# A change to a kernel

A Trainium2 kernel in Tile for eight cores. Each change is traced through the code before it is run; then its result is given, and at the end why.

## The inputs

From the reference program:

~~~python
D_MODEL = 1024
BATCH = 1
SEQ = 256
DEPTH = 2
CTX_LEN = 256
GRID_W = 64
N_DIFF_HEADS = 4
DIFF_HEAD_DIM = 64
DIFF_V_DIM = 2 * DIFF_HEAD_DIM
DIFF_WIDTH = N_DIFF_HEADS * DIFF_V_DIM
ROPE_FREQS = DIFF_HEAD_DIM // 4
ROPE_THETA = 10000.0
Q_BLOCK = 128
POOL_WINDOWS = (2, 4, 8, 16)
N_POOL_GROUPS = len(POOL_WINDOWS)
POOL_GROUP_DIM = D_MODEL // 8
POOL_WIDTH = N_POOL_GROUPS * POOL_GROUP_DIM
MIX_WIDTH = DIFF_WIDTH + POOL_WIDTH
MIX_IN_WIDTH = 3 * DIFF_WIDTH + POOL_WIDTH
CONV_WIDTH = 31
CONV_CH = D_MODEL
D_FF = 2816
N_MOD = 9
N_EVEN = (DEPTH + 1) // 2
N_ODD = DEPTH // 2
ALPHA = (2.0 * DEPTH) ** 0.25
BETA = (8.0 * DEPTH) ** -0.25
FFN_HALF = 0.5
LN_EPS = 1e-5
kernel_name = 'hybrid_diffattn_pool_conformer_dit'
_first_inputs = setup_float32
~~~

The reference program's inputs, by name, type and shape, before any split over the cores:

~~~text
x: bfloat16 [1, 256, 1024]
c: bfloat16 [1, 1024]
ctx: bfloat16 [1, 256, 1024]
c_ctx: bfloat16 [1024]
w_ada: bfloat16 [2, 1024, 9216]
b_ada: bfloat16 [2, 9216]
ln_g: bfloat16 [2, 3, 1024]
ln_b: bfloat16 [2, 3, 1024]
w_ffn_in: bfloat16 [2, 2, 1024, 5632]
w_ffn_out: bfloat16 [2, 2, 2816, 1024]
w_mix_in: bfloat16 [1, 1024, 2048]
w_mix_out: bfloat16 [1, 1024, 1024]
lam_q1: bfloat16 [1, 64]
lam_k1: bfloat16 [1, 64]
lam_q2: bfloat16 [1, 64]
lam_k2: bfloat16 [1, 64]
subln_g: bfloat16 [1, 128]
w_pool: bfloat16 [1, 4, 128, 128]
pool_scale: bfloat16 [1, 512]
w_c1: bfloat16 [1, 1024, 2048]
b_c1: bfloat16 [1, 2048]
w_dw: bfloat16 [1, 31, 1024]
b_dw: bfloat16 [1, 1024]
conv_ln_g: bfloat16 [1, 1024]
conv_ln_b: bfloat16 [1, 1024]
w_c2: bfloat16 [1, 1024, 1024]
b_c2: bfloat16 [1, 1024]
~~~

## The kernel

This version passes the check below. Parts that the changes do not touch are left out, as marked.

~~~python
import math
from contextlib import ExitStack
import ml_dtypes
import numpy as np
import concourse.bass as bass
from concourse import mybir
F32 = mybir.dt.float32
I32 = mybir.dt.int32
BF = mybir.dt.bfloat16
ALU = mybir.AluOpType
AF = mybir.ActivationFunctionType
AX = mybir.AxisListType
G8 = [list(range(8))]
ALPHA = math.sqrt(2.0)
EPS = 1e-5
LAM0 = 0.8 - 0.6
RM, RB, RC = 1594946432.0, -2.2533779, 2.28256796
def input_shard_spec():
    return {"w_ffn_out": (None, None, ("core_a", "core_b", "hbm"), None)}
def _rope_tables():
    t = np.arange(256)
    pos = np.stack([t // 64, t % 64]).astype(np.float32)
    inv = (np.float32(10000.0) ** (-np.arange(16, dtype=np.float32) / np.float32(16))).astype(np.float32)
    p = np.arange(128)
    axis, pair, f = (p // 32) % 2, (p // 16) % 2, p % 16
    ang = pos[axis] * inv[f][:, None]
    rot = np.zeros((128, 128), np.float32)
    src = np.where(pair == 0, p + 16, p - 16)
    rot[src, p] = np.where(pair == 0, -1.0, 1.0)
    return np.cos(ang).astype(np.float32), np.sin(ang).astype(np.float32), rot
def _pool_bands():
    out = np.zeros((8, 2, 128, 128), np.float32)
    for r in range(8):
        win, half = (2, 4, 8, 16)[r % 4], r // 4
        for c in range(128):
            pos = half * 128 + c
            lo, hi = max(pos - win // 2, 0), min(pos - win // 2 + win, 256)
            col = np.zeros(256, np.float32)
            col[lo:hi] = 1.0 / (hi - lo)
            col[pos] -= 1.0
            out[r, :, :, c] = col.reshape(2, 128)
    return out
def kernel(tc, ins, outs):
# ... lines 44 to 51 left out
    ET = mybir.EngineType
    with ExitStack() as es:
        sb = es.enter_context(tc.sbuf_pool(name="sb", bufs=1))
        wk = es.enter_context(tc.sbuf_pool(name="wk", bufs=2))
        pm = es.enter_context(tc.psum_pool(name="pm", bufs=3))
        py = es.enter_context(tc.psum_pool(name="py", bufs=2))
        pz = es.enter_context(tc.psum_pool(name="pz", bufs=2))
        pst = es.enter_context(tc.psum_pool(name="pst", bufs=1))
        def T(shape, dt, name):
            return sb.tile(shape, dt, name=name)
        def PS(shape, dt=F32, name="mm"):
            return pm.tile(shape, dt, name=name, tag="mm")
        def bc(ap, n):
            return ap.unsqueeze(2).to_broadcast([ap.shape[0], ap.shape[1], n])
        def bk(ap, k):
            return ap.unsqueeze(1).to_broadcast([ap.shape[0], k, ap.shape[1]])
        def mrg(ap):
            return ap.rearrange("p k c t -> p k (c t)")
        V, A, PE = nc.vector, nc.scalar, nc.tensor
# ... lines 71 to 74 left out
        evs = [[T([128, 9, 4, 16], BF, f"ev{i}_{h}") for h in range(2)] for i in range(4)]
        a2as = [[T([128, 8, 4, 16], BF, f"a2a{i}_{h}") for h in range(2)] for i in range(4)]
        rsr = [T([128, 8, 16], F32, f"rsr{i}") for i in range(4)]
# ... lines 78 to 86 left out
        def sem():
            nsem[0] += 1
            return cc.sems[nsem[0] - 1]
        def allgather(dst, src, pat):
            s = sem()
            inc = cc.remote_dma_broadcast_einops(dst, src, remote_sem=s, repeat=pat)
            cc.wait_inc(s, inc, acquire=[dst])
        def alltoall(dst, src, pat):
            s = sem()
            inc = cc.remote_dma_broadcast_einops(dst, src, remote_sem=s, rearrange=pat)
            cc.wait_inc(s, inc, acquire=[dst])
        def ek(i, k):
            return evs[i][k // 4][:, 0:8, k % 4, :]
        def ekx(i, k):
            return evs[i][k // 4][:, :, k % 4, :]
        def put_shift(i, b):
            for h in range(2):
                V.tensor_copy(out=evs[i][h][:, 8], in_=bc(b[:, 4 * h:4 * h + 4], 16))
# ... lines 105 to 109 left out
        stB = T([128, 128], BF, "stB")
# ... lines 111 to 114 left out
        A.dma_start(out=mats[:], in_=c_mats[:])
        A.dma_start(out=stC[0:8, :], in_=ins["c"][:, :].rearrange("o (r f) -> (o r) f", f=128))
        A.dma_start(out=stC[8:16, :], in_=ins["c_ctx"][:].rearrange("(r f) -> r f", f=128))
        A.preload_act_table(AF.Silu)
        adA = wk.tile([128, 8, 1152], BF, name="adA", tag="ada", bufs=1)
        ad0, ad1a, ad1b = adA[:, :, 0:256], adA[:, :, 256:640], adA[:, :, 640:1152]
        xcs = wk.tile([128, 2, 2, 1024], BF, name="xcs", tag="big8", bufs=1)
        xs, cs = xcs[:, 0], xcs[:, 1]
        ada, ba = ins["w_ada"], ins["b_ada"]
        def ada_src(l, off, n):
            return ada[l].rearrange("(k p) n -> p k n", p=128)[:, :, bass.ds(pid * n + off, n)]
        def dma(out, in_, after=None):
            d = nc.sync.dma_start(out=out, in_=in_)
            if after is not None:
                tc.add_manual_dep(d.ins, after.ins.name,
                                  mybir.DependencyInfo(mybir.DependencyClass.Sync, mybir.DependencyReason.DATA),
                                  reason="release this group of loads")
            return d
        dma(xs[:, 0], ins["x"][0, 0:128, :])
        for kk in range(0, 8, 4):
            dma(ad0[:, kk:kk + 4, :], ada_src(0, 0, 256)[:, kk:kk + 4])
        def ba_rows(st, r, l, off, n):
            dma(st[r:r + n, :], ba[l, bass.ds(pid * n * 128 + off, n * 128)].rearrange("(r f) -> r f", f=128))
# ... lines 138 to 140 left out
        class Ffn:
            def __init__(self, l, i):
                self.w1 = wk.tile([128, 8, 2, 352], BF, name="w1", tag="w1", bufs=3)
                self.w2 = wk.tile([128, 3, 1024], BF, name="w2", tag="w2", bufs=3)
                self.src = ins["w_ffn_in"][l, i].rearrange("(k p) (g n) -> p k g n", p=128, g=2)[:, :, :, bass.ds(pid * 352, 352)]
                self.so = ins["w_ffn_out"][l, i]
            def load1(self, kk, g, after=None):
                dma(self.w1[:, kk:kk + 4, g, :], self.src[:, kk:kk + 4, g, :], after)
            def load2(self, after=None, j0=0, j1=3):
                if j0 < min(j1, 2):
                    dma(self.w2[:, j0:min(j1, 2), :], self.so[128 * j0:128 * min(j1, 2), :].rearrange("(j p) n -> p j n", p=128), after)
                    after = None
                if j1 == 3:
                    dma(self.w2[0:96, 2, :], self.so[256:352, :], after)
            def load(self, after=None):
                for i, (kk, g) in enumerate(((0, 0), (4, 0), (0, 1), (4, 1))):
                    self.load1(kk, g, after if i == 0 else None)
                self.load2()
        W = [Ffn(0, 0)]
        W[0].load1(0, 0)
        W[0].load1(4, 0)
        ident = mats[:, 0, :]
# ... lines 163 to 168 left out
        def warm(n):
            ps = PS([128, 512])
            for _ in range(n):
                PE.matmul(ps[:], lhsT=junk[:, 0:128], rhs=junk[:], start=True, stop=True)
        def rsqrt(rs, v, tmp):
            y, h = tmp
            V.tensor_scalar(out=y.bitcast(I32), in0=v.bitcast(I32), scalar1=-0.5, scalar2=RM, op0=ALU.mult, op1=ALU.add)
            yield
            V.tensor_tensor(out=h, in0=y, in1=y, op=ALU.mult)
            yield
            V.tensor_tensor(out=h, in0=h, in1=v, op=ALU.mult)
            yield
            yield V.scalar_tensor_tensor(out=h, in0=h, scalar=RB, in1=h, op0=ALU.add, op1=ALU.mult)
            Norm.rs_op[0] = V.scalar_tensor_tensor(out=rs, in0=h, scalar=RC, in1=y, op0=ALU.add, op1=ALU.mult)
# ... lines 183 to 192 left out
        class ModVec:
            def __init__(self, adw, ntile, bias, dst, pool=None):
                self.adw, self.n, self.bias, self.dst = adw, ntile, bias, dst
                self.ps = (pool or pm).tile([128, ntile, 2], F32, name="mod", tag="z" if pool else "mm")
            def mm(self, lo, hi):
                for t in range(lo, hi):
                    for k in range(8):
                        PE.matmul(self.ps[:, t, :], lhsT=self.adw[:, k, t * 128:(t + 1) * 128], rhs=silc[:, :, k],
                                  start=(k == 0), stop=(k == 7))
            def send(self):
                loc = wk.tile([128, self.n, 2], F32, name="mloc", tag=f"mloc{self.n}", bufs=1)
                r = V.tensor_tensor(out=loc[:], in0=self.ps[:], in1=bc(self.bias, 2), op=ALU.add)
                allgather(self.dst[:].rearrange("p (r t) s -> p r t s", r=8), loc[:], "R p t s -> S p R t s")
                return r
        def modvec(adw, ntile, bias, dst):
            mod = ModVec(adw, ntile, bias, dst)
            mod.mm(0, ntile)
            return mod.send()
        s0 = T([128, 8, 2], F32, "s0")
        def to_T(src, a, hi=None, lo=None):
            ps = [pool.tile([128, 4, 128], BF, name="xT", tag=tag) for pool, tag in (lo or (pm, "mm"), hi or (py, "y"))]
            for k in range(8):
                PE.transpose(ps[k // 4][:, k % 4, :], src[:, a, k * 128:(k + 1) * 128], ident)
            return ps
        def mod_in(xt, s):
            hm = wk.tile([128, 8, 128], BF, name="hm", tag="hm", bufs=4)
            for k in range(4):
                V.tensor_scalar(out=hm[:, k, :], in0=xt[0][:, k, :], scalar1=s0[:, k, s:s + 1], scalar2=m0[:, k, s:s + 1],
                                op0=ALU.mult, op1=ALU.add)
            for k in range(4, 8):
                A.activation(hm[:, k, :], xt[1][:, k - 4, :], AF.Identity, bias=m0[:, k, s:s + 1], scale=s0[:, k, s:s + 1])
            return hm
        def own_resid(xt, name, hs=(0, 1), h=None):
            if h is None:
                h = T([128, 8, 16], F32, name)
            for i in hs:
                V.tensor_scalar(out=h[:, 4 * i:4 * i + 4], in0=xt[i][:, :, bass.ds(pidv * 16, 16)], scalar1=ALPHA, scalar2=None, op0=ALU.mult)
            return h
        gt = T([128, 5, 8], F32, "gt")
        def gate(idx, src_ap, mul):
            V.tensor_scalar(out=gt[:, idx, :], in0=src_ap, scalar1=mul, scalar2=None, op0=ALU.mult)
            return gt[:, idx, :]
        class Chunk:
            def __init__(self, rhs, w, recv, rs=None, shift=False):
                self.rhs, self.w, self.recv, self.rs, self.shift = rhs, w, recv, rs, shift
            def g_mm(self, j, gu, ks=range(8)):
                m = 96 if j == 2 else 128
                if j == 0 and gu == 0 and 0 in ks:
                    self.a = wk.tile([128, 3, 128], BF, name="act", tag="act")
                    self.ps = {}
                if gu == 0 and 0 in ks:
                    self.ps[j] = PS([128, 2, 144 if self.shift else 128])
                for k in ks:
                    PE.matmul(self.ps[j][0:m, gu, :], lhsT=self.w.w1[:, k, gu, j * 128:j * 128 + m], rhs=self.rhs(k),
                              start=(gu == 0 and k == 0), stop=(k == 7), skip_group_check=True)
            def silu(self, j):
# ... lines 249 to 251 left out
                self.sl[j] = wk.tile([128, 128], F32, name="sl", tag="sl", bufs=3)
# ... lines 253 to 255 left out
                if self.shift:
                    if j == 0:
                        self.w.bias = wk.tile([128, 3, 2], F32, name="bw", tag="bw")
                    V.tensor_copy(out=self.w.bias[0:m, j, :], in_=self.ps[j][0:m, :, 128])
                self.sc[j] = wk.tile([128, 2, 128], F32, name="sc", tag="sc", bufs=3)
                V.tensor_tensor(out=self.sc[j][0:m], in0=self.ps[j][0:m, :, 0:128], in1=bk(self.rs[0:m], 2), op=ALU.mult)
                A.activation(self.sl[j][0:m, :], self.sc[j][0:m, 0, :], AF.Silu, bias=self.w.bias[0:m, j, 0:1])
            def mul(self, j):
                m = 96 if j == 2 else 128
                if self.rs is None:
                    V.tensor_tensor(out=self.a[0:m, j, :], in0=self.sl[j][0:m, :], in1=self.ps[j][0:m, 1, :], op=ALU.mult)
                else:
                    V.scalar_tensor_tensor(out=self.a[0:m, j, :], in0=self.sc[j][0:m, 1, :], scalar=self.w.bias[0:m, j, 1:2],
                                           in1=self.sl[j][0:m, :], op0=ALU.add, op1=ALU.mult)
            def mm1x(self, j):
                for ks in (range(4), range(4, 8)):
                    for gu in range(2):
                        self.g_mm(j, gu, ks)
            def mm1(self, j, mul=True):
                self.mm1x(j)
                self.silu(j)
                if mul:
                    self.mul(j)
            def mm2(self, js, ds=range(8)):
                if 0 in js and 0 in ds:
                    self.ys = [py.tile([128, 4, 128], F32, name="y", tag="y") for _ in range(2)]
                for j in js:
                    for d in ds:
                        m = 96 if j == 2 else 128
                        self.end = PE.matmul(self.ys[d // 4][:, d % 4, :], lhsT=self.w.w2[0:m, j, d * 128:(d + 1) * 128], rhs=self.a[0:m, j, :],
                                             start=(j == 0 and d % 4 == 0), stop=(j == 2), skip_group_check=True)
            def send(self, mid=None):
                s = sem()
                inc = 0
                for hh in range(2):
                    if hh == 1 and mid is not None:
                        mid()
                    part = wk.tile([128, 8, 4, 16], BF, name="part", tag=f"part{hh}")
                    self.sent = A.copy(out=part[:], in_=self.ys[hh][:].rearrange("p k (s t) -> p s k t", s=8))
                    inc += cc.remote_dma_broadcast_einops(self.recv[hh][:], part[:], remote_sem=s, rearrange="R p S k t -> S p R k t")
                cc.wait_inc(s, inc, acquire=[t[:] for t in self.recv])
            def fold_mm(self):
                self.zt = pz.tile([128, 8, 16], F32, name="z", tag="z")
                for h in range(2):
                    for r in range(8):
                        PE.matmul(self.zt[:, 4 * h:4 * h + 4, :].rearrange("p k t -> p (k t)"), lhsT=ident,
                                  rhs=self.recv[h][:, r].rearrange("p k t -> p (k t)"), start=(r == 0), stop=(r == 7))
            def fold_vec(self, g, hres, hook=None):
                self.ln = Norm(self.zt[:], 16, g, hres, hook)
        class Norm:
            rs_op = [None]
            def __init__(self, y, n, g=None, hres=None, hook=None):
                self.n = n
                self.zbq = wk.tile([128, 8, 2, n], BF, name="zbq", tag=f"zbq{n}")
# ... lines 310 to 315 left out
                t = wk.tile([128, 8, n], F32, name="zt", tag=f"zt{n}")
                z = wk.tile([128, 8, n], F32, name="zs", tag=f"zs{n}")
# ... lines 318 to 324 left out
            def stats(self):
                n = self.n
                self.st = pst.tile([128, 2, n], F32, name="st", tag="st")
                for k in range(8):
                    PE.matmul(self.st[:].rearrange("p i t -> p (i t)"), lhsT=ones[:], rhs=self.zbq[:, k].rearrange("p i t -> p (i t)"),
                              start=(k == 0), stop=(k == 7))
            def center(self):
                n = self.n
                q = wk.tile([128, 4, n], F32, name="nq", tag=f"nq{n}", bufs=4)
                self.q = [q[:, i, :] for i in range(4)]
                self.rs = self.q[1]
                self.zc = wk.tile([128, 8, n], F32, name="zc", tag=f"zc{n}", bufs=4 if n == 16 else 1)
            def mu(self):
                V.tensor_copy(out=self.q[3], in_=self.st[:, 0, :])
            def mu2(self):
                V.tensor_tensor(out=self.q[2], in0=self.q[3], in1=self.q[3], op=ALU.mult)
            def var(self):
                V.scalar_tensor_tensor(out=self.q[0], in0=self.st[:, 1, :], scalar=EPS, in1=self.q[2], op0=ALU.add, op1=ALU.subtract)
            def sub(self):
                V.tensor_tensor(out=self.zc[:], in0=self.z, in1=bk(self.st[:, 0, :], 8), op=ALU.subtract)
            def norm(self, g, hooks=()):
# ... lines 346 to 349 left out
                self.zg = wk.tile([128, 8, n], F32, name="zg", tag=f"zg{n}", bufs=2 if n == 16 else 1)
# ... lines 351 to 354 left out
                for i, _ in enumerate(rsqrt(self.rs, self.q[0], self.q[2:4])):
                    if i == 1:
                        V.tensor_tensor(out=self.zg[:], in0=self.zc[:], in1=bc(g, n), op=ALU.mult)
                    if i in hooks:
                        hooks[i]()
            def out(self, o, b, then=(None, None)):
                hs = (slice(0, 4), slice(4, 8))
                for h in hs:
                    V.tensor_tensor(out=self.zg[:, h], in0=self.zg[:, h], in1=bk(self.rs, 4), op=ALU.mult)
                if self.last is not None:
                    self.last()
                for h, f in zip(hs, then):
                    self.done = V.tensor_tensor(out=o[:, h], in0=self.zg[:, h], in1=bc(b[:, h], self.n), op=ALU.add)
                    if f is not None:
                        f()
            def again(self, o, g, b, eng):
                n = self.n
                eng.tensor_tensor(out=self.zc[:], in0=self.zc[:], in1=bc(g, n), op=ALU.mult)
                eng.tensor_tensor(out=self.zc[:], in0=self.zc[:], in1=bk(self.rs, 8), op=ALU.mult)
                eng.tensor_tensor(out=o, in0=self.zc[:], in1=bc(b, n), op=ALU.add)
            def send_early(self, gb, ev, rsd, hooks=()):
                hooks = dict(hooks)
                run = lambda k: hooks[k]() if k in hooks else None
                hm = wk.tile([128, 8, self.n], BF, name="hmo", tag=f"hmo{self.n}")
                self.center()
                gain = lambda h: V.tensor_tensor(out=hm[:, 4 * h:4 * h + 4], in0=self.zc[:, 4 * h:4 * h + 4], in1=bc(gb[0][:, 4 * h:4 * h + 4], self.n), op=ALU.mult)
                self.sub()
                self.mu()
                for h, f in enumerate((self.mu2, self.var)):
                    self.sent = gain(h)
                    allgather(ev[h][:, 0:8], hm[:, 4 * h:4 * h + 4], "R p k t -> S p R k t")
                    if h == 0:
                        run("z")
                    f()
                run("g")
                for i, _ in enumerate(rsqrt(self.rs, self.q[0], self.q[2:4])):
                    run(i)
                self.done = self.rs_op[0]
                return lambda: allgather(rsd[:], self.rs, "R p t -> S p R t")
            def send(self, gb, ev, hooks=()):
                hm = wk.tile([128, 8, self.n], BF, name="hmo", tag=f"hmo{self.n}")
                self.norm(gb[0][:], hooks)
                self.out(hm[:], gb[1][:])
                def go():
                    s, inc = sem(), 0
                    for h in range(2):
                        inc += cc.remote_dma_broadcast_einops(ev[h][:, 0:8], hm[:, 4 * h:4 * h + 4, :], remote_sem=s, repeat="R p k t -> S p R k t")
                    cc.wait_inc(s, inc, acquire=[ev[h][:, 0:8] for h in range(2)])
                return go
        nv = [0]
        def vec8():
            nv[0] += 1
            return T([128, 8], F32, f"v8_{nv[0]}")
# ... lines 408 to 411 left out
        V.tensor_copy(out=vG[:], in_=psG[:, 0:5])
# ... lines 413 to 421 left out
        for kk in range(0, 8, 4):
            dma(ad1a[:, kk:kk + 4, :], ada_src(0, 2048, 384)[:, kk:kk + 4])
        dma(cs[:, 0], ins["ctx"][0, 0:128, :])
        wmi = T([128, 8, 4, 128], BF, "wmi")
        rope = T([128, 2, 256], F32, "rope")
# ... lines 427 to 439 left out
        V.tensor_scalar(out=s0[:], in0=m0[:, 8:16, :], scalar1=1.0, scalar2=None, op0=ALU.add)
# ... lines 441 to 446 left out
        for gu in range(2):
# ... lines 448 to 455 left out
        srcm = ins["w_mix_in"][0].rearrange("(k p) (g n) -> p k g n", p=128, g=4)[:, :, :, bass.ds(hd * 128, 128)]
        def mod_affine(li, shift, scale):
            g, b = vec8(), vec8()
            V.scalar_tensor_tensor(out=g[:], in0=scale, scalar=1.0, in1=lng[:, li * 8:li * 8 + 8], op0=ALU.add, op1=ALU.mult)
            V.scalar_tensor_tensor(out=b[:], in0=scale, scalar=1.0, in1=lnb[:, li * 8:li * 8 + 8], op0=ALU.add, op1=ALU.mult)
            V.tensor_tensor(out=b[:], in0=b[:], in1=shift, op=ALU.add)
            return g, b
# ... lines 463 to 465 left out
        def resid(out, ln, li, eng=V):
            ln.again(out, lnA[:, 0, li * 8:li * 8 + 8], lnA[:, 1, li * 8:li * 8 + 8], eng)
        def slot(cur, prev, g, hres, gb, ev, early=(), late=None, resid0=None):
            cur.mm1(0)
            for gu in range(2):
                cur.g_mm(1, gu, range(4))
            if early:
                early[0]()
            for gu in range(2):
                cur.g_mm(1, gu, range(4, 8))
            cur.silu(1)
            for f in early[1:]:
                f()
            prev.fold_mm()
            prev.fold_vec(g() if callable(g) else g, hres, lambda: cur.mul(1))
            cur.mm1x(2)
            cur.mm2((0,), range(4))
            prev.ln.stats()
            cur.silu(2)
            if late is not None:
                late()
            cur.mul(2)
            if resid0 is not None:
                resid0()
            go = prev.ln.send(gb() if callable(gb) else gb, ev)
            cur.mm2((0,), range(4, 8))
            cur.mm2((1,))
            cur.mm2((2,))
            cur.send()
            go()
        def rslot(cur, prev=None, g=None, hres=None, then=None, ln=None, stats=True):
            cur.mm1x(0)
            if ln is not None and stats:
                ln.stats()
            cur.mm1x(1)
            def first():
                cur.silu(0)
                cur.silu(1)
                cur.mul(0)
                cur.mul(1)
            if ln is not None:
                cur.mm1x(2)
                then(ln, {"g": lambda: (first(), cur.silu(2)), 1: lambda: cur.mul(2)})()
                for j in range(3):
                    cur.mm2((j,))
                cur.send()
                return
            cur.silu(0)
            cur.silu(1)
            prev.fold_mm()
            prev.fold_vec(g, hres, lambda: cur.mul(0))
            cur.mul(1)
            cur.mm1x(2)
            cur.mm2((0,), range(4))
            prev.ln.stats()
            cur.silu(2)
            mid = then(prev.ln, {"z": lambda: cur.mul(2)})
            cur.mm2((0,), range(4, 8))
            cur.mm2((1,))
            cur.mm2((2,))
            cur.send(mid)
        mv = {}
        vH = T([128, 13], F32, "vH")
        def mod00():
            mod = ModVec(ad1a, 3, vG[:, 2:5], m1a, pz)
            mod.mm(0, 3)
            mv["loc"] = mod.send()
            psA = pst.tile([128, 128], BF, name="psA", tag="st")
            PE.transpose(psA[:], stA[:], ident)
            V.tensor_copy(out=vA[:], in_=psA[:])
            psH = py.tile([128, 32], BF, name="psH", tag="y")
            PE.transpose(psH[:], stH[:], ident[0:32, 0:32])
            V.tensor_copy(out=vH[:], in_=psH[:, 0:13])
        def mod0():
            mv["g0l"] = gate(0, m1a[:, 0:8, 0], 0.5)
            mv["g0c"] = gate(1, m1a[:, 0:8, 1], 0.5)
        hmc, hc, xct = [], [], []
        flat = T([128, 4, 8, 128], BF, "flat")
        def flatten(ev, i):
            for h in range(2):
                V.tensor_copy(out=flat[:, i, 4 * h:4 * h + 4].rearrange("p k (r t) -> p k r t", r=8), in_=ev[h][:, 0:8].rearrange("p r k t -> p k r t"))
        def ctx_T(a):
            xct.append(to_T(cs, a, (pz, "z")))
        def ctx_in(a):
            hmc.append(mod_in(xct[a], 1))
        def ctx_h(a):
            hc.append(own_resid(xct[a], f"hc{a}"))
        h1 = T([128, 8, 2, 16], F32, "h1")
        def first():
            mod00()
            dma(cs[:, 1], ins["ctx"][0, 128:256, :], mv["loc"])
            for kk in range(0, 8, 4):
                dma(ad1b[:, kk:kk + 4, :], ada_src(0, 5120, 512)[:, kk:kk + 4])
        def gbl0():
            mv["gbl"] = mod_affine(0, m1a[:, 8:16, 0], m1a[:, 16:24, 0])
            return mv["gbl"]
        slot(latB, latA, lambda: mv["g0l"], hl[0][:], gbl0, evs[0],
             early=(first, lambda: ctx_T(0), mod0), late=lambda: ctx_in(0), resid0=lambda: ctx_h(0))
        g0l, g0c, gbl = (mv[n] for n in ("g0l", "g0c", "gbl"))
        gbc = mod_affine(0, m1a[:, 8:16, 1], m1a[:, 16:24, 1])
        for g in (1, 0, 2):
            dma(wmi[:, :, g, :], srcm[:, :, g, :], latB.sent if g == 1 else None)
        ctxA = Chunk(lambda k: hmc[0][:, k, :], W[0], a2as[2])
        ctxB = Chunk(lambda k: hmc[1][:, k, :], W[0], a2as[3])
        slot(ctxA, latB, g0l, hl[1][:], gbl, evs[1],
             early=(lambda: None, lambda: ctx_T(1)), late=lambda: ctx_in(1), resid0=lambda: ctx_h(1))
        dma(rope[:], c_rope[:, :].rearrange("p (a t) -> p a t", a=2), ctxA.sent)
        W.append(Ffn(0, 1))
        dma(wmi[:, :, 3, :], srcm[:, :, 3, :])
        W[1].load1(0, 0)
        for kk, gu in ((4, 0), (0, 1)):
            W[1].load1(kk, gu)
        modvec(ad1b, 4, vH[:, 0:4], m1b)
        slot(ctxB, ctxA, g0c, hc[0][:], gbc, evs[2])
        vB = T([128, 64], F32, "vB")
        dwt = wk.tile([128, 31, 128], BF, name="dwt", tag="big8", bufs=1)
        def dwt_part(lo, hi):
            for t in range(lo, hi):
                nc.gpsimd.tensor_scalar(out=dwt[:, t, :], in0=ident, scalar1=vB[:, 16 + t:17 + t], scalar2=None, op0=ALU.mult)
        wmo = wk.tile([128, 8, 1024], BF, name="wmo", tag="wsq", bufs=1)
        srco = ins["w_mix_out"][0].rearrange("(k p) n -> p k n", p=128)
        W[1].load1(4, 1, ctxB.sent)
        for k0, k1 in ((0, 2), (2, 3)):
            dma(wmo[:, k0:k1], srco[:, k0:k1])
        def lam1(lame):
            nlam = T([128, 1], F32, "nlam")
            V.scalar_tensor_tensor(out=nlam[:], in0=lame[:, 1:2], scalar=-LAM0, in1=lame[:, 0:1], op0=ALU.add, op1=ALU.subtract)
            return nlam
        def proj(out, g, ev):
            for k in range(8):
                i = PE.matmul(out, lhsT=wmi[:, k, g, :], rhs=ek(ev, k), start=(k == 0), stop=(k == 7))
            return i
        qT = T([128, 128], BF, "qT")
        kT = T([128, 4, 128], BF, "kT")
        vs = T([128, 4, 128], BF, "vs")
        us = T([128, 2, 128], BF, "us")
        psq = pz.tile([128, 2, 128], F32, name="psq", tag="z")
        rcol = T([128, 1], F32, "rcol")
        bv = T([128, 128], F32, "bv")
        def lat_k(a):
            pk = PS([128, 128])
            proj(pk[:], 1, a)
            raw = wk.tile([128, 128], BF, name="raw", tag="raw")
            A.copy(out=raw[:], in_=pk[:])
            t1 = wk.tile([128, 128], F32, name="rt1", tag="rt1")
            return raw, t1, pk
        def rope_cos(t1, pk, a):
            V.tensor_tensor(out=t1[:], in0=pk[:], in1=rope[:, 0, a * 128:(a + 1) * 128], op=ALU.mult)
        def rotate(raw):
            pr = PS([128, 128])
            PE.matmul(pr[:], lhsT=mats[:, 1, :], rhs=raw[:], start=True, stop=True)
            return pr
        def rope_sin(pr, sin):
            t2 = wk.tile([128, 128], F32, name="rt2", tag="rt2")
            V.tensor_tensor(out=t2[:], in0=pr[:], in1=sin, op=ALU.mult)
            return t2
        def rope_add(out, t1, t2):
            V.tensor_tensor(out=out, in0=t1[:], in1=t2[:], op=ALU.add)
        def lat_vu(a):
            pv = PS([128, 256])
            for k in range(8):
                i = PE.matmul(pv[:], lhsT=flat[:, a, k, :], rhs=wmi[:, k, 2:4, :].rearrange("p g n -> p (g n)"),
                              start=(k == 0), stop=(k == 7))
            A.copy(out=vs[:, a, :], in_=pv[:, 0:128])
            A.copy(out=us[:, a, :], in_=pv[:, 128:256])
            return i
        def ctx_k(a):
            pk = PS([128, 128])
            i = proj(pk[:], 1, a)
            A.copy(out=kT[:, a, :], in_=pk[:])
            return i
        def ctx_v3():
            pv = pz.tile([128, 128], F32, name="pv3", tag="z")
            for k in range(8):
                PE.matmul(pv[:], lhsT=flat[:, 3, k, :], rhs=wmi[:, k, 2, :], start=(k == 0), stop=(k == 7))
            V.scalar_tensor_tensor(out=vs[:, 3, :], in0=pv[:], scalar=rcol[:], in1=bv[:], op0=ALU.mult, op1=ALU.add)
        def ctx_k3():
            pk = PS([128, 144])
            for k in range(8):
                PE.matmul(pk[:], lhsT=wmi[:, k, 1, :], rhs=ekx(3, k), start=(k == 0), stop=(k == 7))
            bk3 = T([128, 1], F32, "bk3")
            V.tensor_copy(out=bk3[:], in_=pk[:, 128:129])
            kr = T([128, 128], F32, "kr")
            V.tensor_tensor(out=kr[:], in0=pk[:, 0:128], in1=rs3, op=ALU.mult)
            V.tensor_scalar(out=kT[:, 3, :], in0=kr[:], scalar1=bk3[:], scalar2=None, op0=ALU.add)
        def ctx_v(a):
            pv = pz.tile([128, 128], F32, name="pv2", tag="z")
            for k in range(8):
                PE.matmul(pv[:], lhsT=flat[:, a, k, :], rhs=wmi[:, k, 2, :], start=(k == 0), stop=(k == 7))
            (A.copy if a == 2 else V.tensor_copy)(out=vs[:, a, :], in_=pv[:])
        ad2 = wk.tile([128, 8, 1152], BF, name="ad2", tag="ada", bufs=1)
        half = pidv // 4
        qsrc = psq[:, bass.ds(half, 1), :].rearrange("p o t -> p (o t)")
        psB = PS([128, 64], BF)
        PE.transpose(psB[:], stB[0:64, :], ident[0:64, 0:64])
        V.tensor_copy(out=vB[:], in_=psB[:])
        dwt_part(0, 9)
        raw0, t10, pk0 = lat_k(0)
        rope_cos(t10, pk0, 0)
        proj(psq[:, 0, :], 0, 0)
        flatten(evs[0], 0)
        raw1, t11, pk1 = lat_k(1)
        A.preload_act_table_set("natural_log_exp_and_others")
        pr = rotate(raw0)
        rope_add(kT[:, 0, :], t10, rope_sin(pr, rope[:, 1, 0:128]))
        rope_cos(t11, pk1, 1)
        proj(psq[:, 1, :], 0, 1)
        pr = rotate(raw1)
        bb = T([128, 8], BF, "bb")
        V.tensor_copy(out=bb[:], in_=gbc[1][:])
        lamt = T([128, 64], F32, "lamt")
        lams = T([128, 2], F32, "lams")
        for i in range(2):
            V.scalar_tensor_tensor(out=lamt[:], in0=lamv[:, 2 * i, :], scalar=1.0, in1=lamv[:, 2 * i + 1, :], op0=ALU.mult, op1=ALU.mult,
                                   accum_out=lams[:, i:i + 1])
        rope_add(kT[:, 1, :], t11, rope_sin(pr, rope[:, 1, 128:256]))
        lame = T([128, 2], F32, "lame")
        A.activation(lame[:], lams[:], AF.Exp)
        pb = PS([128, 128])
        for k in range(8):
            PE.matmul(pb[:], lhsT=bb[:, k:k + 1].to_broadcast([128, 128]), rhs=wmi[:, k, 2, :], start=(k == 0), stop=(k == 7))
        A.copy(out=bv[:], in_=pb[:])
        qraw = wk.tile([128, 128], BF, name="raw", tag="qraw")
        t1q = wk.tile([128, 128], F32, name="rt1", tag="rt1q")
        V.tensor_copy(out=qraw[:], in_=qsrc)
        V.tensor_tensor(out=t1q[:], in0=qsrc, in1=rope[:, 0, bass.ds(half * 128, 128)], op=ALU.mult)
        pr = rotate(qraw)
        put_shift(3, gbc[1])
        nlam = lam1(lame)
        rope_add(qT[:], t1q, rope_sin(pr, rope[:, 1, bass.ds(half * 128, 128)]))
        ctxB.fold_mm()
        ctxB.fold_vec(g0c, hc[1][:])
        lat_vu(0)
        flatten(evs[1], 1)
        ctxB.ln.stats()
        ctx_k(2)
        for h in range(2):
            A.copy(out=flat[:, 2, 4 * h:4 * h + 4].rearrange("p k (r t) -> p k r t", r=8), in_=evs[2][h][:, 0:8].rearrange("p r k t -> p k r t"))
        lat_vu(1)
        ctxB.ln.send_early(gbc, evs[3], rsr[3])()
        rs3 = rsr[3][:].rearrange("p r t -> p (r t)")
        dwt_part(9, 22)
        dma(wmo[:, 3:6], srco[:, 3:6], ctxB.ln.done)
        dma(wmo[:, 6:8], srco[:, 6:8])
        def ada2(t0, t1):
            return dict(out=ad2[:, :, 128 * t0:128 * t1], in_=ada_src(1, 0, 1152)[:, :, 128 * t0:128 * t1])
        dma(**ada2(0, 4))
        W.append(Ffn(1, 0))
        sca = [py.tile([128, 384], F32, name="sc", tag="y") for _ in range(2)]
# ... lines 715 to 726 left out
        A.copy(out=pld[:], in_=pp[:])
# ... lines 728 to 733 left out
        def turn(m):
            ps = PS([128, 3, 128], BF)
            for kt in range(3):
                PE.transpose(ps[:, kt, :], pex[:, m, kt * 128:(kt + 1) * 128], ident)
            return ps
        flatten(evs[3], 3)
        ppt0 = turn(0)
        A.copy(out=pT[:, 0, 0:3], in_=ppt0[:])
        scb = [pool.tile([128, 128], F32, name="scb", tag=tag) for pool, tag in ((pm, "mm"), (pst, "st"))]
# ... lines 743 to 747 left out
        V.scalar_tensor_tensor(out=nm[:, 1, :], in0=mx[:, 1, :], scalar=-0.125, in1=nm[:, 0, :], op0=ALU.mult, op1=ALU.min)
        V.tensor_tensor(out=la[:, 2, :], in0=nm[:, 1, :], in1=nm[:, 0, :], op=ALU.subtract)
# ... lines 750 to 753 left out
        V.tensor_copy(out=pT[:, 1, 0:3], in_=ppt1[:])
        rj = T([128, 128], F32, "rj")
        V.scalar_tensor_tensor(out=rj[:], in0=rs3, scalar=1.0, in1=ident, op0=ALU.mult, op1=ALU.mult, accum_out=rcol[:])
# ... lines 757 to 759 left out
        poa, pob = (pz.tile([128, 2, 128], F32, name="po", tag="z") for _ in range(2))
# ... lines 761 to 766 left out
        A.copy(out=pT[:, :, 3, :], in_=pptb[:])
        for m in heads:
            PE.matmul(pob[:, m, :], lhsT=pT[:, m, 3, :], rhs=vs[:, 3, :], start=(m == 0), stop=True, skip_group_check=True)
        V.tensor_tensor(out=la[:, 4, :], in0=la[:, 0, :], in1=fa, op=ALU.mult)
# ... lines 771 to 773 left out
        V.tensor_tensor(out=la[:, 5, :], in0=la[:, 4, :], in1=la[:, 1, :], op=ALU.add)
        w = la[:, 6, :]
        V.reciprocal(out=w, in_=la[:, 5, :])
        mixs = T([128, 8, 2, 16], BF, "mixs")
        V.tensor_tensor(out=w[:, 1:2], in0=w[:, 1:2], in1=nlam[:], op=ALU.mult)
        o0 = T([128, 128], F32, "o0")
        o1 = T([128, 128], F32, "o1")
        V.tensor_scalar(out=o0[:], in0=oa[0][:], scalar1=w[:, 0:1], scalar2=None, op0=ALU.mult)
# ... lines 782 to 784 left out
        o0, o1 = o1, o0
        mixp = lambda: V.tensor_scalar(out=mixs[:, :, 1, :], in0=pp2[:].rearrange("p (s t) -> p s t", s=8), scalar1=vA[:, 123:124], scalar2=None, op0=ALU.mult)
        rr = T([128, 4], F32, "rr")
        V.scalar_tensor_tensor(out=o0[:], in0=o1[:], scalar=1.0 / 128.0, in1=o1[:], op0=ALU.mult, op1=ALU.mult, accum_out=rr[:, 0:1])
        A.activation(rr[:, 1:2], rr[:, 0:1], AF.Ln, bias=epsT[:])
        A.activation(rr[:, 2:3], rr[:, 1:2], AF.Exp, scale=-0.5)
        A.preload_act_table(AF.Silu)
        mixp()
        on = T([128, 128], BF, "on")
        V.tensor_scalar(out=on[:], in0=o1[:], scalar1=rr[:, 2:3], scalar2=1.0 - LAM0, op0=ALU.mult, op1=ALU.mult)
        pot = PS([128, 128], BF)
        PE.transpose(pot[:], on[:], ident)
        mk = V.tensor_scalar(out=mixs[:, :, 0, :], in0=pot[:].rearrange("p (s t) -> p s t", s=8),
                        scalar1=vA[:, 122:123], scalar2=None, op0=ALU.mult)
        alltoall(mixr[:], mixs[:], "R p S c t -> S p R c t")
        dma(**ada2(4, 9), after=mk)
        gb = mod_affine(1, m1b[:, 8:16, 0], m1b[:, 16:24, 0])
        g2 = gate(2, m1b[:, 24:32, 0], 0.5)
        put_shift(0, gb[1])
        mod2 = ModVec(ad2, 9, vH[:, 4:13], m2, pz)
        mod2.mm(0, 4)
        dwt_part(22, 31)
        def square_mm(w, rhs, g5, hres, gb, pair, nwarm):
            lns = []
            def mm(out, r, ds):
                for d in ds:
                    for k in range(8):
                        PE.matmul(out[:, d, :], lhsT=w[:, k, d * 128:(d + 1) * 128], rhs=r(k), start=(k == 0), stop=(k == 7))
            def norm(a, ps):
                lns.append(Norm(ps, 16, g5, hres[:, :, a, :]))
            def send(a):
                (nwarm[a] if callable(nwarm[a]) else lambda: warm(nwarm[a]))()
                lns[a].send_early(gb, evs[pair + a], rsr[pair + a])()
            if rhs(0, None) is not None:
                ps = pz.tile([128, 8, 32], F32, name="ysq", tag="z")
# ... lines 820 to 828 left out
            else:
                pss = [pz.tile([128, 8, n], F32, name="ysq", tag="z") for n in (16, 32)]
# ... lines 831 to 845 left out
        def chunks(w, pair, recv):
            return [Chunk(lambda k, a=a: (ek if a else ekx)(pair + a, k), w, a2as[recv + a], rsr[pair + a][:].rearrange("p r t -> p (r t)"), a == 0)
                    for a in range(2)]
        def early(gb, i):
            return lambda ln, hooks: ln.send_early(gb, evs[i], rsr[i], hooks)
        f2 = chunks(W[1], 0, 0)
        f3 = chunks(W[2], 2, 2)
        def f2a(ln, hooks):
            r = early(gb, 1)(ln, hooks)
            for j in range(3):
                W[1].load2(ln.sent if j == 0 else None, j, j + 1)
            W[2].load1(0, 0)
            mod2.send()
            return r
# ... lines 860 to 873 left out
        wc2 = wk.tile([128, 8, 1024], BF, name="wc2", tag="wsq", bufs=1)
# ... lines 875 to 886 left out
        for kk in (0, 2):
# ... lines 888 to 893 left out
        def glu_mm(a):
# ... lines 895 to 903 left out
            sc = wk.tile([128, 2, 128], F32, name="sc", tag="sc", bufs=3)
            rs = rsr[a][:].rearrange("p r t -> p (r t)")
            V.tensor_tensor(out=sc[:, 1, :], in0=pa[:, 1, 0:128], in1=rs, op=ALU.mult)
            sg = wk.tile([128, 128], F32, name="sg", tag="sg")
# ... lines 908 to 910 left out
            return sc, sg
        def glu(a, sc, sg):
            V.scalar_tensor_tensor(out=zp[:, 15 + a * 128:143 + a * 128], in0=sg[:], scalar=1.0, in1=sc[:, 0, :], op0=ALU.add, op1=ALU.mult)
        def dwconv(pc, lo, hi, taps):
            for t in taps:
                PE.matmul(pc[:, 0:hi - lo], lhsT=dwt[:, t, :], rhs=zp[:, t + lo:t + hi], start=(t == taps[0]), stop=(t == taps[-1]))
# ... lines 917 to 925 left out
        for kk in (4, 6):
            dma(wc2[:, kk:kk + 2], srcw[:, kk:kk + 2], f3[1].ln.done if kk == 4 else None)
        pc = py.tile([128, 144], F32, name="pc", tag="y")
# ... lines 929 to 933 left out
        pc = py.tile([128, 144], F32, name="pc", tag="y")
# ... lines 935 to 943 left out
        V.tensor_tensor(out=acc[0][:], in0=acc[0][:], in1=acc[1][:], op=ALU.add)
        V.tensor_scalar(out=zcv[:, 0:7, 0, :], in0=pc0[:, 0:112].rearrange("p (s t) -> p s t", t=16), scalar1=bdw, scalar2=None, op0=ALU.add)
        V.tensor_tensor(out=zcv[:, 7, 0, :], in0=pc[:, 0:16], in1=acc[0][:, 0:16], op=ALU.add)
# ... lines 947 to 950 left out
        GP = nc.gpsimd
# ... lines 952 to 959 left out
        V.tensor_tensor(out=cq[:, 4:8], in0=cv[:, 4:8], in1=cv[:, 4:8], op=ALU.mult)
        cst = pst.tile([128, 2, 32], F32, name="cst", tag="st")
# ... lines 962 to 967 left out
        V.tensor_copy(out=cn[:, 3, :], in_=cst[:, 0, :])
        def csub(a):
            V.tensor_tensor(out=cz[a][:], in0=convr[:, :, a, :], in1=bk(cst[:, 0, 16 * a:16 * a + 16], 8), op=ALU.subtract)
        def cmul(a):
            V.tensor_tensor(out=cz[a][:], in0=cz[a][:], in1=bc(vB[:, 0:8], 16), op=ALU.mult)
        csub(0)
        V.tensor_tensor(out=cn[:, 2, :], in0=cn[:, 3, :], in1=cn[:, 3, :], op=ALU.mult)
        V.scalar_tensor_tensor(out=cn[:, 0, :], in0=cst[:, 1, :], scalar=EPS, in1=cn[:, 2, :], op0=ALU.add, op1=ALU.subtract)
# ... lines 976 to 978 left out
        for a in range(2):
# ... lines 980 to 982 left out
            if a == 0:
                csub(1)
                cmul(1)
        gb = mod_affine(4, m2[:, 48:56, 0], m2[:, 56:64, 0])
        g4 = gate(4, m2[:, 64:72, 0], 0.5)
        put_shift(2, gb[1])
        h5 = T([128, 8, 2, 16], F32, "h5")
        lnc = square_mm(wc2, lambda k, a: None if a is None else cact[:, a, k, :] if a < 2 else cact[:, :, k, :], m2[:, 40:48, 0], h4b, gb, 2, (2,))
        f4 = chunks(W[3], 2, 0)
        brow = T([64, 256], BF, "brow")
        diag = T([64, 16], F32, "diag")
        V.tensor_reduce(out=diag[:], in_=ident[0:64, 0:64].rearrange("p (q t) -> p t q", q=4), axis=AX.X, op=ALU.max)
        rslot(f4[0], then=early(gb, 3), ln=lnc[1])
        for q in range(4):
            dma(brow[16 * q:16 * q + 16, :], ins["ln_b"][1, 2, 256 * q:256 * q + 256].partition_broadcast(16))
        def finish(ln):
            fin = wk.tile([128, 2, 4, 16], BF, name="fin", tag="fin")
            sc = wk.tile([64, 32], F32, name="fsc", tag="fsc")
            col = wk.tile([64, 1], F32, name="fcol", tag="fcol")
            ln.center()
            ln.mu()
            ln.sub()
            ln.mu2()
            gain = lambda i: V.tensor_tensor(out=fin[:, i], in0=ln.zc[:].rearrange("p (q i) t -> p i q t", i=2)[:, i],
                                             in1=bc(lng[:, 40:48].rearrange("p (q i) -> p i q", i=2)[:, i], 16), op=ALU.mult)
            gain(0)
            ln.var()
            gain(1)
            steps = rsqrt(None, ln.q[0], ln.q[2:4])
            next(steps)
            next(steps)
            V.tensor_tensor(out=sc[:, 0:16], in0=ln.q[2][0:64, :], in1=diag[:], op=ALU.mult)
            next(steps)
            next(steps)
            V.scalar_tensor_tensor(out=sc[:, 16:32], in0=ln.q[3][0:64, :], scalar=RC, in1=sc[:, 0:16], op0=ALU.add, op1=ALU.mult, accum_out=col[:])
            return fin, col
        def emit(fc, a):
            fin, col = fc
            fsb = wk.tile([64, 256], BF, name="fsb", tag="fsb")
            pf = PS([64, 2, 128], BF)
            for i in range(2):
                PE.transpose(pf[:, i, :], fin[:, i].rearrange("p q t -> p (q t)"), ident)
            V.scalar_tensor_tensor(out=fsb[:], in0=pf[:].rearrange("p i f -> p (i f)"), scalar=col[:], in1=brow[:], op0=ALU.mult, op1=ALU.add)
            s, inc = sem(), 0
            for q in range(4):
                inc += cc.remote_dma_broadcast_einops(outr[a][:, q, :], fsb[16 * q:16 * q + 16, :], remote_sem=s, repeat="R p c -> S (R p) c")
            cc.wait_inc(s, inc, acquire=[outr[a][:]])
            nc.sync.dma_start(out=outs[0][0, a * 128:(a + 1) * 128, :], in_=outr[a][:].rearrange("p q c -> p (q c)"))
        for a in range(2):
            resid(h5[:, :, a, :], lnc[a], 4)
        fins = []
        def final(ln, hook):
            hook["z"]()
            fins.append(finish(ln))
        rslot(f4[1], f4[0], g4, h5[:, :, 0, :], final)
        fin0, = fins
        emit(fin0, 0)
        f4[1].fold_mm()
        f4[1].fold_vec(g4, h5[:, :, 1, :])
        f4[1].ln.stats()
        emit(finish(f4[1].ln), 1)
~~~

## The check

Each version is built for the chip and then run in the instruction-level simulator with its race detector on. The run must end, and the outputs must be finite and agree with the reference within bounds. A version can fail by a data race, a semaphore race, a deadlock, NaN or inf, wrong values, a read of memory that it has not written, or a refusal by the build. The simulator fills memory that was never written with NaN and refuses most reads of bytes that still belong to an earlier tile. Tile gives a tile its slot at its first write; tiles of one tag take their slots in the order in which the code first writes them, while other ready work may be reordered; a deadlock over slots is found when the kernel is built.

## Change 1, to the kernel above

~~~diff
--- before.py
+++ after.py
@@ -372,7 +372,7 @@
                 eng.tensor_tensor(out=self.zc[:], in0=self.zc[:], in1=bc(g, n), op=ALU.mult)
                 eng.tensor_tensor(out=self.zc[:], in0=self.zc[:], in1=bk(self.rs, 8), op=ALU.mult)
                 eng.tensor_tensor(out=o, in0=self.zc[:], in1=bc(b, n), op=ALU.add)
-            def send_early(self, gb, ev, rsd, hooks=()):
+            def send_early(self, gb, ev, rsd, hooks=(), lnexp=False):
                 hooks = dict(hooks)
                 run = lambda k: hooks[k]() if k in hooks else None
                 hm = wk.tile([128, 8, self.n], BF, name="hmo", tag=f"hmo{self.n}")
@@ -386,6 +386,11 @@
                     if h == 0:
                         run("z")
                     f()
+                if lnexp:
+                    A.activation(self.q[2], self.q[0], AF.Ln)
+                    self.done = A.activation(self.rs, self.q[2], AF.Exp, scale=-0.5)
+                    run("g")
+                    return lambda: allgather(rsd[:], self.rs, "R p t -> S p R t")
                 run("g")
                 for i, _ in enumerate(rsqrt(self.rs, self.q[0], self.q[2:4])):
                     run(i)
@@ -541,8 +546,8 @@
             mv["g0c"] = gate(1, m1a[:, 0:8, 1], 0.5)
         hmc, hc, xct = [], [], []
         flat = T([128, 4, 8, 128], BF, "flat")
-        def flatten(ev, i):
-            for h in range(2):
+        def flatten(ev, i, hs=(0, 1)):
+            for h in hs:
                 V.tensor_copy(out=flat[:, i, 4 * h:4 * h + 4].rearrange("p k (r t) -> p k r t", r=8), in_=ev[h][:, 0:8].rearrange("p r k t -> p k r t"))
         def ctx_T(a):
             xct.append(to_T(cs, a, (pz, "z")))
@@ -573,7 +578,7 @@
         W.append(Ffn(0, 1))
         dma(wmi[:, :, 3, :], srcm[:, :, 3, :])
         W[1].load1(0, 0)
-        for kk, gu in ((4, 0), (0, 1)):
+        for kk, gu in ((4, 0),):
             W[1].load1(kk, gu)
         modvec(ad1b, 4, vH[:, 0:4], m1b)
         slot(ctxB, ctxA, g0c, hc[0][:], gbc, evs[2])
@@ -584,7 +589,7 @@
                 nc.gpsimd.tensor_scalar(out=dwt[:, t, :], in0=ident, scalar1=vB[:, 16 + t:17 + t], scalar2=None, op0=ALU.mult)
         wmo = wk.tile([128, 8, 1024], BF, name="wmo", tag="wsq", bufs=1)
         srco = ins["w_mix_out"][0].rearrange("(k p) n -> p k n", p=128)
-        W[1].load1(4, 1, ctxB.sent)
+        W[1].load1(0, 1, ctxB.sent)
         for k0, k1 in ((0, 2), (2, 3)):
             dma(wmo[:, k0:k1], srco[:, k0:k1])
         def lam1(lame):
@@ -656,10 +661,6 @@
         ad2 = wk.tile([128, 8, 1152], BF, name="ad2", tag="ada", bufs=1)
         half = pidv // 4
         qsrc = psq[:, bass.ds(half, 1), :].rearrange("p o t -> p (o t)")
-        psB = PS([128, 64], BF)
-        PE.transpose(psB[:], stB[0:64, :], ident[0:64, 0:64])
-        V.tensor_copy(out=vB[:], in_=psB[:])
-        dwt_part(0, 9)
         raw0, t10, pk0 = lat_k(0)
         rope_cos(t10, pk0, 0)
         proj(psq[:, 0, :], 0, 0)
@@ -667,42 +668,47 @@
         raw1, t11, pk1 = lat_k(1)
         A.preload_act_table_set("natural_log_exp_and_others")
         pr = rotate(raw0)
-        rope_add(kT[:, 0, :], t10, rope_sin(pr, rope[:, 1, 0:128]))
-        rope_cos(t11, pk1, 1)
+        t20 = rope_sin(pr, rope[:, 1, 0:128])
         proj(psq[:, 1, :], 0, 1)
         pr = rotate(raw1)
+        rope_cos(t11, pk1, 1)
+        rope_add(kT[:, 0, :], t10, t20)
+        qraw = wk.tile([128, 128], BF, name="raw", tag="qraw")
+        t1q = wk.tile([128, 128], F32, name="rt1", tag="rt1q")
+        V.tensor_copy(out=qraw[:], in_=qsrc)
+        t21 = rope_sin(pr, rope[:, 1, 128:256])
+        V.tensor_tensor(out=t1q[:], in0=qsrc, in1=rope[:, 0, bass.ds(half * 128, 128)], op=ALU.mult)
+        rope_add(kT[:, 1, :], t11, t21)
+        psB = PS([128, 64], BF)
+        PE.transpose(psB[:], stB[0:64, :], ident[0:64, 0:64])
+        ctxB.fold_mm()
+        pr = rotate(qraw)
+        lat_vu(0)
+        ctxB.fold_vec(g0c, hc[1][:])
+        rope_add(qT[:], t1q, rope_sin(pr, rope[:, 1, bass.ds(half * 128, 128)]))
         bb = T([128, 8], BF, "bb")
         V.tensor_copy(out=bb[:], in_=gbc[1][:])
+        put_shift(3, gbc[1])
+        ctxB.ln.stats()
+        ctx_k(2)
+        pb = PS([128, 128])
+        for k in range(8):
+            PE.matmul(pb[:], lhsT=bb[:, k:k + 1].to_broadcast([128, 128]), rhs=wmi[:, k, 2, :], start=(k == 0), stop=(k == 7))
+        for h in range(2):
+            A.copy(out=flat[:, 2, 4 * h:4 * h + 4].rearrange("p k (r t) -> p k r t", r=8), in_=evs[2][h][:, 0:8].rearrange("p r k t -> p k r t"))
+        lat_vu(1)
+        A.copy(out=bv[:], in_=pb[:])
+        ctxB.ln.send_early(gbc, evs[3], rsr[3], {"z": lambda: flatten(evs[1], 1, (0,)), "g": lambda: flatten(evs[1], 1, (1,))}, True)()
         lamt = T([128, 64], F32, "lamt")
         lams = T([128, 2], F32, "lams")
         for i in range(2):
             V.scalar_tensor_tensor(out=lamt[:], in0=lamv[:, 2 * i, :], scalar=1.0, in1=lamv[:, 2 * i + 1, :], op0=ALU.mult, op1=ALU.mult,
                                    accum_out=lams[:, i:i + 1])
-        rope_add(kT[:, 1, :], t11, rope_sin(pr, rope[:, 1, 128:256]))
         lame = T([128, 2], F32, "lame")
         A.activation(lame[:], lams[:], AF.Exp)
-        pb = PS([128, 128])
-        for k in range(8):
-            PE.matmul(pb[:], lhsT=bb[:, k:k + 1].to_broadcast([128, 128]), rhs=wmi[:, k, 2, :], start=(k == 0), stop=(k == 7))
-        A.copy(out=bv[:], in_=pb[:])
-        qraw = wk.tile([128, 128], BF, name="raw", tag="qraw")
-        t1q = wk.tile([128, 128], F32, name="rt1", tag="rt1q")
-        V.tensor_copy(out=qraw[:], in_=qsrc)
-        V.tensor_tensor(out=t1q[:], in0=qsrc, in1=rope[:, 0, bass.ds(half * 128, 128)], op=ALU.mult)
-        pr = rotate(qraw)
-        put_shift(3, gbc[1])
         nlam = lam1(lame)
-        rope_add(qT[:], t1q, rope_sin(pr, rope[:, 1, bass.ds(half * 128, 128)]))
-        ctxB.fold_mm()
-        ctxB.fold_vec(g0c, hc[1][:])
-        lat_vu(0)
-        flatten(evs[1], 1)
-        ctxB.ln.stats()
-        ctx_k(2)
-        for h in range(2):
-            A.copy(out=flat[:, 2, 4 * h:4 * h + 4].rearrange("p k (r t) -> p k r t", r=8), in_=evs[2][h][:, 0:8].rearrange("p r k t -> p k r t"))
-        lat_vu(1)
-        ctxB.ln.send_early(gbc, evs[3], rsr[3])()
+        V.tensor_copy(out=vB[:], in_=psB[:])
+        dwt_part(0, 9)
         rs3 = rsr[3][:].rearrange("p r t -> p (r t)")
         dwt_part(9, 22)
         dma(wmo[:, 3:6], srco[:, 3:6], ctxB.ln.done)
@@ -798,6 +804,7 @@
                         scalar1=vA[:, 122:123], scalar2=None, op0=ALU.mult)
         alltoall(mixr[:], mixs[:], "R p S c t -> S p R c t")
         dma(**ada2(4, 9), after=mk)
+        W[1].load1(4, 1)
         gb = mod_affine(1, m1b[:, 8:16, 0], m1b[:, 16:24, 0])
         g2 = gate(2, m1b[:, 24:32, 0], 0.5)
         put_shift(0, gb[1])
@@ -995,7 +1002,7 @@
         rslot(f4[0], then=early(gb, 3), ln=lnc[1])
         for q in range(4):
             dma(brow[16 * q:16 * q + 16, :], ins["ln_b"][1, 2, 256 * q:256 * q + 256].partition_broadcast(16))
-        def finish(ln):
+        def finish(ln, lnexp=False):
             fin = wk.tile([128, 2, 4, 16], BF, name="fin", tag="fin")
             sc = wk.tile([64, 32], F32, name="fsc", tag="fsc")
             col = wk.tile([64, 1], F32, name="fcol", tag="fcol")
@@ -1007,6 +1014,12 @@
                                              in1=bc(lng[:, 40:48].rearrange("p (q i) -> p i q", i=2)[:, i], 16), op=ALU.mult)
             gain(0)
             ln.var()
+            if lnexp:
+                V.scalar_tensor_tensor(out=sc[:, 0:16], in0=ln.q[0][0:64, :], scalar=1.0, in1=diag[:], op0=ALU.mult, op1=ALU.mult, accum_out=sc[:, 16:17])
+                A.activation(sc[:, 17:18], sc[:, 16:17], AF.Ln)
+                A.activation(col[:], sc[:, 17:18], AF.Exp, scale=-0.5)
+                gain(1)
+                return fin, col
             gain(1)
             steps = rsqrt(None, ln.q[0], ln.q[2:4])
             next(steps)
@@ -1035,9 +1048,10 @@
             hook["z"]()
             fins.append(finish(ln))
         rslot(f4[1], f4[0], g4, h5[:, :, 0, :], final)
+        A.preload_act_table_set("natural_log_exp_and_others")
         fin0, = fins
         emit(fin0, 0)
         f4[1].fold_mm()
         f4[1].fold_vec(g4, h5[:, :, 1, :])
         f4[1].ln.stats()
-        emit(finish(f4[1].ln), 1)
+        emit(finish(f4[1].ln, True), 1)
~~~

### Trace

1. The hunks, in the diff's order.
   - `send_early` gains `lnexp`: two ACT activations on `q[0]`, `q[2]` and `rs` (`q[1]`), then hook `"g"`, then the return.
   - `flatten` gains `hs`: it can write one half of `flat[:, i]`.
   - `W[1].load1(0, 1)` moves to after `ctxB.sent`, and `load1(4, 1)` to after the second `ada2` load. Both touch tag "w1".
   - The `psB` transpose and the `vB` copy are split and moved later, and `dwt_part(0, 9)` follows them (tag "mm", `dwt` of tag "big8").
   - The block from `rope_sin` to `send_early` is reordered: tags "mm", "z", "raw", "qraw", "rt1", "rt2"; tiles `flat`, `kT`, `qT`, `bv`, `evs[3]`, `vs`, `us`.
   - `finish` gains `lnexp`, writing `sc[:, 0:18]` and `col`. A table preload is added before the tail.

2. `lnexp` in `send_early`. `f()` on the second trip is `var`, which writes `q[0]` and is the last reader of `q[2]`, the squared mean. The added `A.activation(self.q[2], self.q[0], AF.Ln)` then overwrites `q[2]`, and the Exp writes `rs` with scale -0.5, so `rs = (var + EPS)^-0.5`. All are F32 SBUF operands of shape [128, 16]. Is `done` usable by `dma(..., ctxB.ln.done)`? It is the return value of an ACT instruction, as is `ctxB.sent`, which is used the same way. The returned closure sends `self.rs`, now written by the Exp. Ln and Exp are both in the preloaded set `natural_log_exp_and_others`, which the Trainium skill's ScalarE page names as holding both. Nothing is wrong here.

3. The weight loads. `W[1].w1` is filled by (0,0), (4,0), then (0,1), then (4,1), so all four quarters are still loaded. The first reader is `f2`, built after the moved `load1(4, 1)`. The quarter is therefore written in program order before its read, and Tile makes that a dependency.

4. PSUM tag "mm", with three slots. The first writes run: `pk0`, `pk1`, `pr`, `pr`, `psB`, `pr` for q, `pv` of `lat_vu(0)`, `pk` of `ctx_k(2)`, `pb`, `pv` of `lat_vu(1)`. `psB` is held until `V.tensor_copy(out=vB[:], in_=psB[:])`, which is written after `nlam`. Can that close a cycle? With `psB` in one slot, two remain. `pr` is released by `rope_sin`, and `pv` by its two ACT copies. `pk` and `pb` then take those two slots; `pk` is released by `A.copy(out=kT[:, a, :], ...)`, and `lat_vu(1)` takes its slot. `pb` is released by the `bv` copy, which follows the `vs` and `us` copies on ACT. Slots come from a free pool, so each step proceeds without the slot of `psB`. For its data the `vB` copy needs only the transpose. No cycle appears.

5. Tag "z", with two slots: `psq` is read last by the `t1q` product, which is written before `ctxB.fold_mm()`. The `zt` of that fold is the next tile of the tag. Tag "rt2" has two slots: `t20`, `t21`, and the q tile, which waits for `rope_add(kT[:, 0, :], t10, t20)`, already written earlier. Both close.

6. Names and moved reads. `vB` is written before `dwt_part(0, 9)`, its first reader on Pool. `bb` is written before the `pb` matmuls, and `put_shift(3, ...)` fills column 8 of `evs[3]` before `ctx_k3`. `lame` is written before `lam1`.

7. `flat`. Who writes `flat[:, a]` before each `lat_vu(a)`? For a = 0, the unchanged `flatten(evs[0], 0)` comes before `lat_vu(0)`. For a = 2, the two `A.copy(out=flat[:, 2, ...` come before `ctx_v(2)`. For a = 1, the old order was `flatten(evs[1], 1)`, then `ctx_k(2)`, the copies, `lat_vu(1)`. The diff deletes that call. The replacement sits in the hooks: `{"z": lambda: flatten(evs[1], 1, (0,)), "g": lambda: flatten(evs[1], 1, (1,))}`.

8. Those lambdas run only when `send_early` reaches `run("z")`, after the first gain, and `run("g")`, after the Exp. The order after the change is `lat_vu(1)`, then `A.copy(out=bv[:], in_=pb[:])`, then `ctxB.ln.send_early(...)`. So `lat_vu(1)` is traced first. Its first trip is k = 0: `lhsT=flat[:, 1, 0, :]`; k = 3 reads `flat[:, 1, 3, :]`; k = 7 reads `flat[:, 1, 7, :]`. None of the eight [128, 128] blocks has a writer so far in the program.

9. Could Tile put the later `flatten` first? Dependencies come from the access history in the order of the trace: a read of `flat[:, 1]` followed by a write is a WAR, so the write waits for the matmuls. Reordering moves only independent work and cannot reverse this pair. Could some other line have filled the region? `flat` is made once by `flat = T([128, 4, 8, 128], BF, "flat")` in a pool of one buffer under its own name. The printed writes before this point are to index 0 and index 2 only, and the stretch from `flat`'s creation to `send_early` is printed in full.

10. The consequence. The tile already has its address, from the write of `flat[:, 0]`, so nothing about slots blocks the read. The eight matmuls take bytes that were never written, filled with NaN. The product goes to `vs[:, 1, :]` and `us[:, 1, :]`, and from there would reach attention and pooling as NaN. This happens on every core and every schedule.

11. The remaining places. In `finish(…, True)`, the accumulator `sc[:, 16:17]` is disjoint from the output `sc[:, 0:16]`, within [64, 32]. `diag` holds 1 where p % 16 equals t, so the sum is the variance of token p % 16, and Ln and Exp give its inverse root in `col`. All operands start at partition 0. The added table preload comes after the last Silu in program order. Parts of `square_mm`, `norm` and `silu` are left out, and nothing here rests on them.

12. Weighing. The only fault found is certain: `lat_vu(1)` reads `flat[:, 1]` before anything writes it, because `flatten(evs[1], 1)` moved into hooks that run after it. The NaN in `vs` and `us` follows from that read. The forecast is a failure whose first event is a read of memory that was never written, with NaN on the way as its symptom.

Verdict before the run: it reads memory that it has not written, or goes out of bounds (chance of passing: 3 in 100).

### Result

The version read memory that it had not written, or went out of bounds.

~~~text
concourse.bass_interp.WorkerFailure: Worker process crashed during simulation: 4 (exit code 1), 5 (exit code 1), 6 (exit code 1)
Worker 4 raised RuntimeError: Attempt to read data for sbuf tensor flat_398 (id: 70) accessed memory that's uninitialized
(The other workers' errors are in this exception's `raised`, and on stderr.)
~~~

## Trying a fix

Steps 7 to 10 found this fault. Worker 4's uninitialized `flat_398` (id 70) is their `flat`, read at index 1 by `lat_vu(1)`. The read must follow both hooks, so the call moves behind `send_early`, which keeps the hooked flattening. No other printed `lat_vu` or `ctx_v` lacks its writer.

~~~diff
--- before.py
+++ after.py
@@ -697,7 +697,7 @@
         for h in range(2):
             A.copy(out=flat[:, 2, 4 * h:4 * h + 4].rearrange("p k (r t) -> p k r t", r=8), in_=evs[2][h][:, 0:8].rearrange("p r k t -> p k r t"))
-        lat_vu(1)
         A.copy(out=bv[:], in_=pb[:])
         ctxB.ln.send_early(gbc, evs[3], rsr[3], {"z": lambda: flatten(evs[1], 1, (0,)), "g": lambda: flatten(evs[1], 1, (1,))}, True)()
+        lat_vu(1)
         lamt = T([128, 64], F32, "lamt")
         lams = T([128, 2], F32, "lams")
~~~

Both halves of `flat[:, 1]` are written before the eight matmuls read them, so they become ordinary dependencies. The order of the "mm" tiles stays `pk`, `pb`, `pv`, and `psB` still leaves two of three slots to circulate. `vs` and `us` at index 1 are still written before attention and pooling. What remains is a fault that the first one hid, perhaps in the Ln and Exp path or a left-out line; none is visible. Chance of passing: 88 in 100.

The patched version passed the check.

The run confirms that the patched version passes the simulator check as a whole; it was not run on a chip. The patch cures the fault, for the matmuls of `lat_vu(1)` now depend on both flattened halves. Given up is its place ahead of `send_early`: its ACT copies now come after the Ln and Exp in program order. The calls of `ctx_v` and the reads of `vs` and `us` at index 1 stand in left-out lines, so what the try says of them rests on those lines and on the run. The printed code shows no other place to mend. No hunk was tested alone.

## Why change 1 failed

The deciding rule comes from Tile's tracking of reads and writes: a read traced before a write is ordered before it. Before the change, the standalone `flatten(evs[1], 1)` stood ahead of `lat_vu(1)` and protected the read.

A chip would be harmed: the matmuls would take whatever bytes SBUF held, and `vs[:, 1]` and `us[:, 1]` would be wrong without an error (not run).

The trace in hindsight. The forecast was right, by the true cause. Steps 7 to 9 decided it, and they hold. Recounted: eight matmuls, k = 0 to 7, ten first writes of tag "mm" in step 4, and earlier writes to indices 0 and 2 only.

The NaN that steps 10 and 12 expect in `vs` and `us` does not appear in the message: the run stopped at the read itself.

The patched version keeps the other parts of change 1, such as the Ln and Exp path and the moved `load1` calls, and passes with them, so the doubts closed in steps 2 to 6 and 11 are settled together for the simulator, though no part was tested alone. The forecast rested on none of the left-out lines that step 11 names. The order that steps 6 and 7 give for `ctx_k3` and `ctx_v(2)` does rest on left-out lines, where both are called.

To carry over. When a producer is moved into a callback, find where the callback is called and compare that place with each consumer in program order; Tile orders a read traced before its write ahead of that write.
